# A change to a kernel

A Trainium2 kernel in Tile for eight cores. Each change is traced through the code before it is run; then its result is given, and at the end why.

## The inputs

From the reference program:

~~~python
D_MODEL = 1024
BATCH = 1
SEQ = 1024
DEPTH = 1
MIX_WIDTH = D_MODEL
RET_HEADS = 4
RET_DK = MIX_WIDTH // (2 * RET_HEADS)
RET_DV = MIX_WIDTH // (2 * RET_HEADS)
RET_WIDTH = RET_HEADS * RET_DV
RET_CHUNK = 128
DIFF_HEADS = 4
DIFF_DQK = MIX_WIDTH // (4 * DIFF_HEADS)
DIFF_DV = 2 * DIFF_DQK
DIFF_WIDTH = DIFF_HEADS * DIFF_DV
Q_BLOCK = 128
IN_SPLITS = [RET_HEADS * RET_DK, RET_HEADS * RET_DK, RET_WIDTH, RET_WIDTH,
             DIFF_HEADS * 2 * DIFF_DQK, DIFF_HEADS * 2 * DIFF_DQK, DIFF_WIDTH]
IN_COLS = sum(IN_SPLITS)
IN_OFFSETS = [int(o) for o in np.cumsum(IN_SPLITS)[:-1]]
PEER_HEADS = 8
PEER_TOPK = 16
N_KEYS = 128
N_EXPERTS = N_KEYS * N_KEYS
PEER_DQ = 256
PEER_TOKEN_BLOCK = 128
RMS_EPS = 1e-6
NEG_INF = -1e30
kernel_name = "hybrid_retnet_diffattn_peer"
_drawn_inputs = setup_float32
def setup_float32(seed: int = 0) -> dict:
    key = jax.random.key(0)
    ks = jax.random.split(key, 13)
    f = jnp.float32
    x = jax.random.normal(ks[0], (BATCH, SEQ, D_MODEL), f)
    norm_mix_g = 1.0 + 0.02 * jax.random.normal(ks[1], (DEPTH, D_MODEL), f)
    w_in = jax.random.normal(ks[2], (DEPTH, D_MODEL, IN_COLS), f) * D_MODEL ** -0.5
    diff_lambda = 0.1 * jax.random.normal(ks[3], (DEPTH, 4, DIFF_DQK), f)
    diff_subln_g = 1.0 + 0.02 * jax.random.normal(ks[4], (DEPTH, DIFF_DV), f)
    w_out = jax.random.normal(ks[5], (DEPTH, MIX_WIDTH, D_MODEL), f) * MIX_WIDTH ** -0.5
    norm_ffn_g = 1.0 + 0.02 * jax.random.normal(ks[6], (DEPTH, D_MODEL), f)
    peer_wq = jax.random.normal(ks[7], (DEPTH, D_MODEL, PEER_HEADS * PEER_DQ), f) * D_MODEL ** -0.5
    peer_subkeys = jax.random.normal(ks[8], (DEPTH, PEER_HEADS, 2, N_KEYS, PEER_DQ // 2), f) * (PEER_DQ // 2) ** -0.5
    peer_u = jax.random.normal(ks[9], (DEPTH, N_EXPERTS, D_MODEL), f) * D_MODEL ** -0.5
    peer_v = jax.random.normal(ks[10], (DEPTH, N_EXPERTS, D_MODEL), f) * PEER_TOPK ** -0.5
    final_norm_g = 1.0 + 0.02 * jax.random.normal(ks[11], (D_MODEL,), f)
    return {"x": x, "norm_mix_g": norm_mix_g, "w_in": w_in, "diff_lambda": diff_lambda,
            "diff_subln_g": diff_subln_g, "w_out": w_out, "norm_ffn_g": norm_ffn_g,
            "peer_wq": peer_wq, "peer_subkeys": peer_subkeys, "peer_u": peer_u,
            "peer_v": peer_v, "final_norm_g": final_norm_g}
def setup_float32(seed=0):
    import zlib
    import numpy as np
    out = dict(_drawn_inputs(seed))
    spreads = {}
    factors = {'diff_lambda': 7.069, 'diff_subln_g': 4.006, 'norm_ffn_g': 9.808, 'final_norm_g': 8.041}
    for name, (base, spread) in spreads.items():
        noise = np.random.default_rng([zlib.crc32(name.encode()), seed]).standard_normal(out[name].shape)
        drawn = base * np.exp(spread * noise) if base else spread * noise
        out[name] = __import__('jax').numpy.asarray(drawn.astype(out[name].dtype))
    for name, factor in factors.items():
        out[name] = (out[name] * factor).astype(out[name].dtype)
    return out
def setup_inputs():
    return {k: jnp.asarray(v).astype(jnp.bfloat16) for k, v in setup_float32(0).items()}
~~~

## The kernel

This version passes the check below. Parts that the changes do not touch are left out, as marked.

~~~python
from contextlib import ExitStack
import numpy as np
import ml_dtypes
import concourse.bass as bass
import concourse.tile as tile
from concourse import mybir
from concourse.replica_groups import get_hbm_peer
F32 = mybir.dt.float32
F16 = mybir.dt.float16
BF = mybir.dt.bfloat16
U16 = mybir.dt.uint16
OP = mybir.AluOpType
AF = mybir.ActivationFunctionType
AX = mybir.AxisListType
GROUPS = [list(range(8))]
SEG = [16 // (a + 1) for a in range(16)]
START = np.cumsum([0] + SEG)[:16]
NCAND = sum(SEG)
BIGNEG = -3.0e38
def input_shard_spec():
    return {}
def _tables():
# ... lines 23 to 25 left out
    causal = np.zeros((8, 128, 2, 128), np.float32)
    causT = np.zeros((8, 128, 2, 128), np.float32)
    kpos = np.zeros((8, 2, 1, 512), np.float64)
    for c in range(8):
# ... lines 30 to 34 left out
        for u in range(2):
# ... lines 36 to 38 left out
            causal[c, :, u, :] = np.where(qoff[:, None] >= koff[u][None, :], 0.0, -1e30)
            causT[c, :, u, :] = causal[c, :, u, :].T
            kpos[c, u, 0] = slope * (256 * np.arange(4)[:, None] + koff[u][None, :]).reshape(-1)
    startx = np.broadcast_to(START[1:, None], (15, 16))
    dstartx = np.broadcast_to(np.diff(START)[:, None], (15, 16))
    iota16 = np.broadcast_to(np.arange(16)[:, None], (16, 16))
    dec = np.concatenate([startx.reshape(-1), dstartx.reshape(-1), iota16.reshape(-1)])
    return dict(
        dmask=dmask.astype(np.float16),
        causal=np.stack([causal, causT], 2).astype(ml_dtypes.bfloat16),
        kpos=kpos.astype(np.float16),
        ones=np.ones((128, 128), np.float16),
        idf=np.eye(128).astype(np.float16),
        idb=np.eye(128).astype(ml_dtypes.bfloat16),
        iotax=np.broadcast_to(np.arange(128)[None, :, None], (128, 128, 16)).astype(np.float16),
        dec=np.broadcast_to(dec[None], (128, dec.size)).astype(np.float16),
    )
def kernel(tc, ins, outs):
    nc = tc.nc
    tab = {k: nc.inline_tensor(np.ascontiguousarray(v), name="tab_" + k) for k, v in _tables().items()}
    x, w_in, w_out, wq = ins["x"], ins["w_in"], ins["w_out"], ins["peer_wq"]
    out = outs[0]
    ET = mybir.EngineType
# ... lines 62 to 64 left out
    V, S, G, T = nc.vector, nc.scalar, nc.gpsimd, nc.tensor
    K = 1024
    def xchg(dst, src, stream, rearrange=None, repeat=None):
        with tc.collective(replica_groups=GROUPS, shared_outs=[dst], sems=1, stream=stream) as cc:
            (recv,) = cc.sems
            inc = cc.remote_dma_broadcast_einops(dst, src, remote_sem=recv, rearrange=rearrange, repeat=repeat)
            cc.wait_inc(recv, inc, acquire=[dst])
    with ExitStack() as es:
        cst = es.enter_context(tc.sbuf_pool(name="cst", bufs=1))
        big = es.enter_context(tc.sbuf_pool(name="big", bufs=1))
        sm = es.enter_context(tc.sbuf_pool(name="sm", bufs=3))
        psA = es.enter_context(tc.psum_pool(name="psA", bufs=2))
        psB = es.enter_context(tc.psum_pool(name="psB", bufs=4))
        def bt(shape, dt, off, name):
            return big.tile(shape, dt, offset=int(off), name=name)
        def pa(shape, dt, name):
            return psA.tile(shape, dt, name=name, tag="a")
        def pb(shape, dt, name):
            return psB.tile(shape, dt, name=name, tag="b")
        idf = cst.tile([128, 128], F16, name="idf")
        idb = cst.tile([128, 128], BF, name="idb")
        gmix = cst.tile([128, 8], BF, name="gmix")
        gffn = cst.tile([128, 8], BF, name="gffn")
        xt = [bt([128, 2, 1024], BF, (96 + 4 * q) * K, f"x{q}") for q in range(2)]
        xv = x[0].rearrange("(i e two r) d -> e two r i d", e=2, two=2, r=64)
        def load_x(hf):
            for e in range(2):
                nc.sync.dma_start(
                    out=xt[hf][64 * e:64 * e + 64, :, :],
                    in_=xv[e, bass.ds(spar, 1), :, 2 * hf:2 * hf + 2, :].rearrange("o r i d -> (o r) i d"))
        win = {s: bt([128, 8, 128], BF, (112 + 2 * z) * K, f"win{s}") for z, s in enumerate((1, 5, 0, 4))}
# ... lines 96 to 100 left out
        def load_w(s):
            nc.sync.dma_start(out=wdst[s], in_=wv[s, :, :, bass.ds(shead, 1), :].rearrange("p k o c -> p k (o c)"))
        wrm = cst.tile([128, 1], F32, name="wrm")
        G.memset(wrm[:], 0.0)
        S.activation(out=wrm[:], in_=wrm[:], func=AF.Exp)
# ... lines 106 to 112 left out
        ones = cst.tile([128, 128], F16, name="ones")
        nc.scalar.dma_start(out=ones[:], in_=tab["ones"][:, :])
        kA = [bt([128, 512], F16, (129 + 2 * u) * K, f"kA{u}") for u in range(2)]
        kB = [bt([128, 512], F16, (130 + 2 * u) * K, f"kB{u}") for u in range(2)]
        qA = bt([128, 512], F16, 133 * K, "qA")
        qB = bt([128, 512], F16, 134 * K, "qB")
        for t in kA + [qA]:
            G.memset(t[64:128, :], 0.0)
        for t in kB + [qB]:
            G.memset(t[0:64, :], 0.0)
        G.memset(qA[64:65, :], 1.0)
        G.memset(qB[0:1, :], 1.0)
        for u in range(2):
            G.memset(kA[u][96:97, :], 1.0)
            G.memset(kB[u][32:33, :], 1.0)
        onesb = cst.tile([128, 128], BF, name="onesb")
        G.memset(onesb[:], 1.0)
        negh = cst.tile([128, 16], F32, name="negh")
        G.memset(negh[:], -0.5)
        vv = [bt([128, 4, 2, 130], F16, 138 * K + 2304 * u, f"vv{u}") for u in range(2)]
        G.memset(vv[0][:, :, :, 128:130], 1.0)
        nmw = [cst.tile([128, 128], F16, name=f"nmw{z}") for z in range(4)]
        for z in range(4):
            G.memset(nmw[z][:], 0.0)
        for u in range(2):
            kpsrc = tab["kpos"][bass.ds(spid, 1), u, :, :].rearrange("o p j -> (o p) j")
            nc.sync.dma_start(out=kA[u][64:65, :], in_=kpsrc)
            nc.sync.dma_start(out=kB[u][0:1, :], in_=kpsrc)
        causal = bt([128, 2, 2, 128], BF, 128 * K, "causal")
        nc.sync.dma_start(out=causal[:], in_=tab["causal"][bass.ds(spid, 1), :, :, :, :].rearrange("o p z u j -> (o p) z u j"))
        dmask = bt([128, 2, 4, 128], F16, 126 * K, "dmask")
        nc.sync.dma_start(out=dmask[:], in_=tab["dmask"][bass.ds(spid, 1), :, :, :, :].rearrange("o p u d m -> (o p) u d m"))
        dl = cst.tile([128, 4, 64], BF, name="dl")
        nc.sync.dma_start(out=dl[:], in_=ins["diff_lambda"][0:1, :, :].to_broadcast([128, 4, 64]))
        gsub = cst.tile([128, 128], BF, name="gsub")
        nc.sync.dma_start(out=gsub[:], in_=ins["diff_subln_g"][0:1, :].to_broadcast([128, 128]))
        nc.sync.dma_start(out=gffn[:], in_=ins["norm_ffn_g"][0].rearrange("(k p) -> p k", p=128), allow_slow_non_contiguous=True)
        gmf = cst.tile([128, 8], F32, name="gmf")
        V.tensor_copy(out=gmf[:], in_=gmix[:])
        def pow_rstd(dst, n):
            G.tensor_tensor(out=dst, in0=dst, in1=negh[0:n, 0:dst.shape[1]], op=OP.pow)
        ss4 = cst.tile([128, 4], F32, name="ss4")
        rs4 = cst.tile([128, 4], F32, name="rs4")
        rs4h = cst.tile([128, 4], F32, name="rs4h")
        xT = bt([128, 8, 512], F16, 145 * K, "xT")
        rB = bt([128, 512], F32, 165 * K, "rB")
        def xpose(hf):
            ps = [pb([128, 4, 2, 128], BF, f"pt{hf}{z}") for z in range(2)]
            for j in range(2):
                for kt in range(8):
                    T.transpose(ps[kt // 4][:, kt % 4, j, :], xt[hf][:, j, kt * 128:(kt + 1) * 128], idb[:])
            for kt in range(8):
                dst = xT[:, kt, hf * 256:(hf + 1) * 256].rearrange("p (j m) -> p j m", j=2)
                if kt % 2 == 0:
                    V.tensor_scalar(out=dst, in0=ps[kt // 4][:, kt % 4, :, :], scalar1=gmf[:, kt:kt + 1], scalar2=None, op0=OP.mult)
                else:
                    S.activation(out=dst, in_=ps[kt // 4][:, kt % 4, :, :], func=AF.Copy, scale=gmf[:, kt:kt + 1])
        def norms():
            for j in range(4):
                src = xt[j // 2][:, j % 2, :]
                junk = bt([128, 1024], BF, (167 + 2 * (j % 2)) * K, f"junk{j}")
                if j % 2:
                    S.activation(out=junk[:], in_=src, func=AF.Square, accum_out=ss4[:, j:j + 1])
                else:
                    V.scalar_tensor_tensor(out=junk[:], in0=src, scalar=1.0, in1=src, op0=OP.mult, op1=OP.mult, accum_out=ss4[:, j:j + 1])
            V.tensor_scalar(out=rs4[:], in0=ss4[:], scalar1=1.0 / 1024, scalar2=1e-6, op0=OP.mult, op1=OP.add)
            pow_rstd(rs4[:], 128)
            V.tensor_scalar(out=rs4h[:], in0=rs4[:], scalar1=0.5, scalar2=None, op0=OP.mult)
            pr = pb([128, 4, 128], F32, "prB")
            for j in range(4):
                dg = sm.tile([128, 128], F16, name="dg", bufs=2)
                V.tensor_scalar(out=dg[:], in0=idf[:], scalar1=rs4[:, j:j + 1], scalar2=None, op0=OP.mult)
                T.matmul(pr[:, j, :], ones[:], dg[:], start=True, stop=True)
            S.activation(out=rB[:], in_=pr[:].rearrange("p j m -> p (j m)"), func=AF.Copy)
# ... lines 187 to 189 left out
        def proj(s):
            ps = pb([128, 512], F32, "pp")
            for kt in range(8):
                T.matmul(ps[:], win[s][:, kt, :], xT[:, kt, :], start=kt == 0, stop=kt == 7)
            if s == 1:
                V.tensor_tensor(out=kr[0][:], in0=ps[:], in1=rB[:], op=OP.mult)
            elif s == 0:
                V.tensor_tensor(out=qr[:], in0=ps[:], in1=rB[:], op=OP.mult)
            elif s == 5:
                V.tensor_tensor(out=kA[0][0:64, :], in0=ps[0:64, :], in1=rB[0:64, :], op=OP.mult)
                V.tensor_tensor(out=kB[0][64:128, :], in0=ps[64:128, :], in1=rB[64:128, :], op=OP.mult)
            else:
                V.scalar_tensor_tensor(out=qA[0:64, :], in0=ps[0:64, :], scalar=0.125, in1=rB[0:64, :], op0=OP.mult, op1=OP.mult)
                V.scalar_tensor_tensor(out=qB[64:128, :], in0=ps[64:128, :], scalar=0.125, in1=rB[64:128, :], op0=OP.mult, op1=OP.mult)
        def proj_vg(b):
            ps = pb([128, 384], F32, "pp")
            for kt in range(8):
                T.matmul(ps[:], xT[:, kt, b * 128:(b + 1) * 128], wvg[:, kt, :, :].rearrange("p s c -> p (s c)"), start=kt == 0, stop=kt == 7)
            vlast = S.activation(out=vv[0][:, b, :, 0:128], in_=ps[:, 0:256].rearrange("p (s c) -> p s c", s=2), func=AF.Copy, scale=rs4[:, b:b + 1])
            th = sm.tile([128, 128], F32, name="th", bufs=2)
            rg = sm.tile([128, 128], F32, name="rg", bufs=2)
            S.activation(out=th[:], in_=ps[:, 256:384], func=AF.Tanh, scale=rs4h[:, b:b + 1])
            V.tensor_scalar(out=rg[:], in0=ps[:, 256:384], scalar1=rs4[:, b:b + 1], scalar2=None, op0=OP.mult)
            V.scalar_tensor_tensor(out=sil[:, b, :], in0=th[:], scalar=1.0, in1=rg[:], op0=OP.add, op1=OP.mult)
            return vlast
        ysend = bt([128, 8, 2, 64], F16, 161 * K, "ysend")
        yrecv = bt([128, 2, 8, 64], F16, 163 * K, "yrecv")
        nlam = cst.tile([128, 1], F32, name="nlam")
        gsf = cst.tile([128, 128], F32, name="gsf")
        PT, smk = {}, {}
        halves = ((qA, kA, 96), (qB, kB, 32))
        def blk(i):
            return slice(i * 128, (i + 1) * 128)
        def att_max(i):
            n = i + 1
            for q_, k_, row in halves:
                ps = pa([128, 2, 512], F32, "psS")
                for u in range(2):
                    if i:
                        T.matmul(ps[:, u, 0:i * 128], q_[:, blk(i)], k_[u][:, 0:i * 128], start=True, stop=True)
                    T.matmul(ps[:, u, blk(i)], q_[:, blk(i)], k_[u][:, blk(i)], start=True, stop=False)
                    T.matmul(ps[:, u, blk(i)], idb[:], causal[:, 0, u, :], start=False, stop=True)
                with nc.allow_low_precision("row max rounded to fp16"):
                    V.tensor_reduce(out=nmw[i][:, row:row + 1], in_=ps[:, :, 0:n * 128], axis=AX.XY, op=OP.max, negate=True)
        def att_exp(i):
            n = i + 1
            pn = pb([128, 128], F32, "pn")
            T.matmul(pn[:], nmw[i][:], idf[:], start=True, stop=True)
            V.tensor_copy(out=qA[96:97, blk(i)], in_=pn[96:97, :])
            S.activation(out=qB[32:33, blk(i)], in_=pn[32:33, :], func=AF.Copy)
            for z, (q_, k_, row) in enumerate(halves):
                ps = pa([128, 2, 4, 128], F32, "psT")
                for u in range(2):
                    for kb in range(n):
                        T.matmul(ps[:, u, kb, :], k_[u][:, blk(kb)], q_[:, blk(i)], start=True, stop=kb != i)
                        if kb == i:
                            T.matmul(ps[:, u, kb, :], idb[:], causal[:, 1, u, :], start=False, stop=True)
                PT[i, z] = bt([128, 2, 4, 128], F16, (96 + 4 * i + 2 * z) * K, f"PT{i}{z}")
                S.activation(out=PT[i, z][:, :, 0:n, :], in_=ps[:, :, 0:n, :], func=AF.Exp)
        def att_ret(i):
            n = i + 1
            smk[i] = bt([128, 2, 4, 128], F16, (145 + 2 * i) * K, f"smk{i}")
            for u in range(2):
                ps = pb([128, 4, 128], F32, "pr")
                for kb in range(n):
                    T.matmul(ps[:, kb, :], kr[u][:, blk(kb)], qr[:, blk(i)], start=True, stop=True)
                V.tensor_tensor(out=smk[i][:, u, 0:n, :], in0=ps[:, 0:n, :], in1=dmask[:, u, 3 - i:4, :], op=OP.mult)
        po = {}
        def att_av(i):
            if i % 2:
                t = pa([128, 2, 512], F32, "po")
                po[i], po[i - 1] = t[:, 0, 0:390].rearrange("p (z d) -> p z d", z=3), t[:, 1, 0:390].rearrange("p (z d) -> p z d", z=3)
            kbs = [(u, kb) for u in range(2) for kb in range(i + 1)]
            for z in range(3):
                w = 128 if z == 0 else 129
                for t, (u, kb) in enumerate(kbs):
                    lhs = smk[i] if z == 0 else PT[i, z - 1]
                    T.matmul(po[i][:, z, 0:w], lhs[:, u, kb, :], vv[u][:, kb, min(z, 1), 0:w], start=t == 0, stop=t == len(kbs) - 1)
        def att_norm(g):
            ss = sm.tile([128, 2, 2], F32, name="ssy", bufs=2)
            rs = sm.tile([128, 4], F32, name="rsy", bufs=2)
            rs3 = rs[:].rearrange("p (z j) -> p z j", z=2)
            dys = []
            for j in range(2):
                i = 2 * g + j
                jk = sm.tile([128, 128], F16, name="jk", bufs=2)
                S.activation(out=jk[:], in_=po[i][:, 0, 0:128], func=AF.Square, accum_out=ss[:, 0, j:j + 1])
                rz = sm.tile([128, 2], F32, name="rz")
                V.reciprocal(out=rz[:].unsqueeze(2), in_=po[i][:, 1:3, 128:129])
                V.tensor_tensor(out=rz[:, 1:2], in0=rz[:, 1:2], in1=nlam[:], op=OP.mult)
                dy = sm.tile([128, 128], F32, name="dy", bufs=4)
                V.tensor_scalar(out=dy[:], in0=po[i][:, 1, 0:128], scalar1=rz[:, 0:1], scalar2=None, op0=OP.mult)
                V.scalar_tensor_tensor(out=dy[:], in0=po[i][:, 2, 0:128], scalar=rz[:, 1:2], in1=dy[:], op0=OP.mult, op1=OP.add)
                jk2 = sm.tile([128, 128], F16, name="jk", bufs=2)
                S.activation(out=jk2[:], in_=dy[:], func=AF.Square, accum_out=ss[:, 1, j:j + 1])
                dys.append(dy)
            V.tensor_scalar(out=rs3[:, 0, :], in0=ss[:, 0, :], scalar1=4.0 / 128, scalar2=4e-6, op0=OP.mult, op1=OP.add)
            V.tensor_scalar(out=rs3[:, 1, :], in0=ss[:, 1, :], scalar1=1.0 / 128, scalar2=1e-6, op0=OP.mult, op1=OP.add)
            pow_rstd(rs[:], 128)
            yy = sm.tile([128, 2, 2, 128], F16, name="yy", bufs=2)
            for j in range(2):
                i = 2 * g + j
                V.scalar_tensor_tensor(out=yy[:, 0, j, :], in0=po[i][:, 0, 0:128], scalar=rs3[:, 0, j:j + 1], in1=sil[:, i, :], op0=OP.mult, op1=OP.mult)
                V.scalar_tensor_tensor(out=yy[:, 1, j, :], in0=dys[j][:], scalar=rs3[:, 1, j:j + 1], in1=gsf[:], op0=OP.mult, op1=OP.mult)
            return yy
        def att_yT(g, yy):
            pty = pb([128, 2, 2, 128], F16, "pty")
            for k in range(2):
                for j in range(2):
                    T.transpose(pty[:, k, j, :], yy[:, k, j, :], idf[:])
            V.tensor_copy(out=ysend[:, 4 * g:4 * g + 4, :, :].rearrange("p (j s) k m -> p k j s m", j=2), in_=pty[:].rearrange("p k j (s m) -> p k j s m", s=2))
        uT = [bt([128, 8, 128], BF, 2 * K * (e + 4), f"uT{e}") for e in range(16)]
        uview = ins["peer_u"][0]
        un = {}
        def load_u(e1):
            un[e1] = bt([128, 1024], BF, ((155, 157, 159, 171, 173, 175, 177, 179, 181)[e1 % 9]) * K, f"un{e1}")
            return nc.sync.dma_start(out=un[e1][:], in_=uview[bass.ds(spid * 2048 + e1 * 128, 128), :])
        def upose(e1):
            pt = pb([128, 8, 128], BF, "pu")
            for kt in range(8):
                T.transpose(pt[:, kt, :], un[e1][:, kt * 128:(kt + 1) * 128], idb[:])
            if e1 % 2:
                S.activation(out=uT[e1][:], in_=pt[:], func=AF.Copy)
            else:
                V.tensor_copy(out=uT[e1][:], in_=pt[:])
        lp = bt([128, 2, 64], F32, 183 * K, "lp")
        lsum = sm.tile([128, 2], F32, name="lsum")
        lex = sm.tile([128, 2], F32, name="lex")
        dl4 = dl[:].rearrange("p (a b) d -> p a b d", b=2)
        V.tensor_tensor(out=lp[:], in0=dl4[:, :, 0, :], in1=dl4[:, :, 1, :], op=OP.mult)
        V.tensor_reduce(out=lsum[:], in_=lp[:], axis=AX.X, op=OP.add)
        S.activation(out=lex[:], in_=lsum[:], func=AF.Exp)
        V.scalar_tensor_tensor(out=nlam[:], in0=lex[:, 1:2], scalar=-0.2, in1=lex[:, 0:1], op0=OP.add, op1=OP.subtract)
        V.tensor_scalar(out=gsf[:], in0=gsub[:], scalar1=0.8, scalar2=None, op0=OP.mult)
        gnl = cst.tile([128, 8], BF, name="gnl")
        nc.sync.dma_start(out=gnl[:], in_=ins["final_norm_g"][:].rearrange("(k p) -> p k", p=128), allow_slow_non_contiguous=True)
        gnf = cst.tile([128, 8], F32, name="gnf")
        V.tensor_copy(out=gnf[:], in_=gnl[:])
        gff = cst.tile([128, 8], F32, name="gff")
        V.tensor_copy(out=gff[:], in_=gffn[:])
        xpose(0)
        xpose(1)
        norms()
        proj(1)
        proj(5)
        proj(4)
        proj(0)
        ups = iter(range(16))
        def up(k=1):
            for _ in range(k):
                upose(next(ups))
        def after_v(inst):
            tc.add_manual_dep(inst.ins, vdone.ins.name, mybir.DependencyInfo(mybir.DependencyClass.Sync, mybir.DependencyReason.DATA), reason="bulk loads follow the key/value exchange")
        for e1 in range(4):
            load_u(e1)
        remote = [(kr[1][:], kr[0][:]), (kA[1][0:64, :], kA[0][0:64, :]), (kB[1][64:128, :], kB[0][64:128, :]), (vv[1][:], vv[0][:])]
        with tc.collective(replica_groups=GROUPS, shared_outs=[d for d, _ in remote], sems=4, stream="kv") as cc, tc.manual_schedule(engines={ET.PE, ET.SP}):
            vdone = [proj_vg(0), proj_vg(1), proj_vg(2), proj_vg(3)][-1]
            for arm in tc.SwitchCoreId([ET.Pool], n=128):
                peer = get_hbm_peer(arm.pa)
                for (d, s_), sem in zip(remote, cc.sems):
                    cc.remote_dma(d, s_, remote_sem=sem, pid=peer.peer_pid, routing_id=peer.peer_routing_id, dma_engine_mask=peer.peer_dma_mask)
            for (d, s_), sem in zip(remote, cc.sems):
                cc.wait_inc(sem, 16, acquire=[d])
            after_v(load_u(4))
            for e1 in range(5, 9):
                load_u(e1)
            wo = bt([128, 8, 1024], BF, 72 * K, "wo")
            wov = w_out[0].rearrange("(k p) d -> p k d", p=128)
            for q in range(4):
                nc.sync.dma_start(out=wo[:, 2 * q:2 * q + 2, :], in_=wov[:, 2 * q:2 * q + 2, :])
            skn = bt([128, 16, 128], BF, 88 * K, "skn")
            skT = bt([128, 16, 128], BF, 92 * K, "skT")
            nc.sync.dma_start(out=skn[:], in_=ins["peer_subkeys"][0].rearrange("h s k d -> k (h s) d"))
            wqs = bt([128, 8, 2048], BF, 40 * K, "wqs")
            def load_q(kt):
                nc.sync.dma_start(out=wqs[:, kt, :], in_=wq[0, kt * 128:(kt + 1) * 128, :])
            att_max(3)
            att_exp(3)
            att_max(2)
            att_ret(3)
            up()
            load_u(9)
            att_exp(2)
            att_max(1)
            att_ret(2)
            up()
            load_u(10)
            load_q(0)
            att_exp(1)
            att_max(0)
            att_ret(1)
            up()
            load_u(11)
            load_q(1)
            att_av(3)
            att_exp(0)
            att_ret(0)
            up()
            load_u(12)
            load_q(2)
            att_av(2)
            yy1 = att_norm(1)
            up()
            load_u(13)
            load_q(3)
            att_av(1)
            att_av(0)
            yy0 = att_norm(0)
            up()
            load_u(14)
            load_q(4)
            up()
            load_u(15)
            load_q(5)
            load_q(6)
            load_q(7)
            att_yT(1, yy1)
            up(2)
            att_yT(0, yy0)
        xown = bt([128, 1024], BF, 153 * K, "xown")
        nc.sync.dma_start(out=xown[:], in_=x[0, bass.ds(spid * 128, 128), :])
        vt = [bt([128, 1024], BF, 2 * K * e, f"v{e}") for e in range(16)]
        def load_v(e1):
            nc.sync.dma_start(out=vt[e1][:], in_=ins["peer_v"][0][bass.ds(spid * 2048 + e1 * 128, 128), :])
        for e1 in range(4):
            load_v(e1)
        xchg(yrecv[:], ysend[:], "y", rearrange="R p S k m -> S p k R m")
        def skpose():
            for q in range(2):
                pt = pb([128, 8, 128], BF, "pu")
                for kt in range(8):
                    T.transpose(pt[:, kt, :], skn[:, q * 8 + kt, :], idb[:])
                V.tensor_copy(out=skT[:, q * 8:q * 8 + 8, :], in_=pt[:])
        with tc.manual_schedule(engines={ET.PE}):
# ... lines 425 to 428 left out
            sx = sm.tile([128, 2], F32, name="sx", bufs=1)
# ... lines 430 to 439 left out
            rx = sm.tile([128, 1], F32, name="rx", bufs=1)
# ... lines 441 to 443 left out
            dgx = sm.tile([128, 128], F16, name="dg", bufs=2)
            V.tensor_scalar(out=dgx[:], in0=idf[:], scalar1=rx[:], scalar2=None, op0=OP.mult)
            xnT = cst.tile([128, 8, 128], F16, name="xnT")
# ... lines 447 to 456 left out
            def q_mm(g):
                ps = pb([128, 4, 128], F32, "pq")
                for j in range(4):
                    hs = g * 4 + j
                    for kt in range(8):
                        T.matmul(ps[:, j, :], wqs[:, kt, hs * 128:(hs + 1) * 128], xnT[:, kt, :], start=kt == 0, stop=kt == 7)
                V.tensor_copy(out=qT[:, g * 4:g * 4 + 4, :], in_=ps[:])
            def s_mm(g):
                ps2 = pb([128, 4, 128], F32, "pq")
                for j in range(4):
                    hs = g * 4 + j
                    T.matmul(ps2[:, j, :], qT[:, hs, :], skT[:, hs, :], start=True, stop=True)
                S.activation(out=Sc[:, g * 4:g * 4 + 4, :], in_=ps2[:], func=AF.Copy)
# ... lines 470 to 483 left out
            idxs = cst.tile([128, 16, 16], U16, name="idxs")
            cand = bt([128, 8, NCAND], F32, 181 * K, "cand")
            ctop = cst.tile([128, 8, 16], F32, name="ctop")
            cpos = cst.tile([128, 8, 16], U16, name="cpos")
            W3 = cst.tile([128, 3, 8, 16], F16, name="W3")
            WT = cst.tile([128, 3, 128], F16, name="WT")
            def topk():
                for hs in range(16):
                    S2 = sm.tile([128, 128], F32, name="S2", bufs=2)
# ... lines 493 to 497 left out
                idf16 = sm.tile([128, 16, 16], F16, name="idf16", bufs=1)
# ... lines 499 to 509 left out
                for h in range(8):
                    c2 = sm.tile([128, NCAND], F32, name="c2", bufs=2)
# ... lines 512 to 516 left out
                ce = sm.tile([128, 8, 16], F32, name="ce", bufs=1)
                V.tensor_tensor(out=ce[:], in0=ctop[:], in1=ctop[:, :, 0:1].to_broadcast([128, 8, 16]), op=OP.subtract)
                S.activation(out=ce[:], in_=ce[:], func=AF.Exp)
                csum = sm.tile([128, 8], F32, name="csum", bufs=1)
                V.tensor_reduce(out=csum[:], in_=ce[:], axis=AX.X, op=OP.add)
                crec = sm.tile([128, 8], F32, name="crec", bufs=1)
                V.reciprocal(out=crec[:], in_=csum[:])
                V.tensor_tensor(out=W3[:, 0, :, :], in0=ce[:], in1=crec[:].unsqueeze(2).to_broadcast([128, 8, 16]), op=OP.mult)
                pf = sm.tile([128, 8, 16], F16, name="pf", bufs=1)
                V.tensor_copy(out=pf[:], in_=cpos[:])
                d1 = sm.tile([128, 8, 15], F16, name="d1", bufs=1)
# ... lines 528 to 533 left out
                bsum = sm.tile([128, 8, 16], F16, name="bsum", bufs=1)
                isum = sm.tile([128, 8, 16], F16, name="isum", bufs=1)
                def b4(ap, n):
                    return ap.unsqueeze(1).to_broadcast([128, 8, n, 16])
# ... lines 538 to 548 left out
            def wpose():
                ptw = pb([128, 3, 128], F16, "ptw")
                for q in range(3):
                    T.transpose(ptw[:, q, :], W3[:, q, :, :].rearrange("p h k -> p (h k)"), idf[:])
                V.tensor_copy(out=WT[:], in_=ptw[:])
            act = bt([128, 8, 16, 128], F16, 112 * K, "act")
            def u_mm(e1):
                for hf in range(2):
                    ps = pb([128, 512], F32, "pact")
                    for kt in range(8):
                        T.matmul(ps[:], uT[e1][:, kt, :], xall[:, :, kt, hf * 64:(hf + 1) * 64], start=kt == 0, stop=kt == 7)
                    S.activation(
                        out=act[:, 4 * hf:4 * hf + 4, e1, :].rearrange("p i (r t) -> p i r t", t=16),
                        in_=ps[:].rearrange("p (r i t) -> p i r t", r=8, i=4), func=AF.Gelu)
                if e1 + 4 < 16:
                    load_v(e1 + 4)
# ... lines 565 to 570 left out
            def g_mm(i):
                tsl = slice(16 * i, 16 * i + 16)
                def bc(q):
                    return WT[:, q, tsl].unsqueeze(1).to_broadcast([128, 128, 16])
                A, B = oh[0][i % 2], oh[1][i % 2]
# ... lines 576 to 586 left out
                inc = cc.remote_dma_broadcast_einops(gdst[i][:], gs[i][:], remote_sem=cc.sems[i], rearrange="R p S e t -> S p R e t")
                cc.wait_inc(cc.sems[i], inc, acquire=[gdst[i][:]])
            def v_mm(i):
                for eh in range(2):
# ... lines 591 to 594 left out
                for db in range(8):
# ... lines 596 to 604 left out
                    if db == 5 and i:
                        r_sum(i - 1)
                cc = cc_[0]
                inc = cc.remote_dma_broadcast_einops(orecv[i][:], os_[:], remote_sem=cc.sems[8 + i], rearrange="R p S k t -> S p R k t")
                cc.wait_inc(cc.sems[8 + i], inc, acquire=[orecv[i][:]])
            fin = {}
            def r_sum(i):
                o = (100 + 4 * (i % 3)) * K
                a1 = bt([128, 4, 128], F16, o, f"a1_{i}")
                a2 = bt([128, 2, 128], F16, o + 1024, f"a2_{i}")
                ft = bt([128, 8, 16], F32, o + 1536, f"ft{i}")
                fg = bt([128, 8, 16], F32, o + 2048, f"fg{i}")
                sq = bt([128, 8, 16], BF, o + 2560, f"sq{i}")
                rv = orecv[i][:].rearrange("p r k t -> p r (k t)")
                V.tensor_tensor(out=a1[:], in0=rv[:, 0:4, :], in1=rv[:, 4:8, :], op=OP.add)
                V.tensor_tensor(out=a2[:], in0=a1[:, 0:2, :], in1=a1[:, 2:4, :], op=OP.add)
                V.tensor_tensor(out=fg[:], in0=a2[:, 0, :].rearrange("p (k t) -> p k t", t=16), in1=x2T[:, :, 16 * i:16 * i + 16], op=OP.add)
                V.tensor_tensor(out=ft[:], in0=a2[:, 1, :].rearrange("p (k t) -> p k t", t=16), in1=fg[:], op=OP.add)
                S.activation(out=sq[:], in_=ft[:], func=AF.Square)
                V.tensor_tensor(out=fg[:], in0=ft[:], in1=gnf[:].unsqueeze(2).to_broadcast([128, 8, 16]), op=OP.mult)
                pss = pb([128, 16], F32, "pss")
                for k in range(8):
                    T.matmul(pss[:], onesb[:], sq[:, k, :], start=k == 0, stop=k == 7)
                rf = sm.tile([128, 16], F32, name="rf", bufs=2)
                V.tensor_scalar(out=rf[:], in0=pss[:], scalar1=1.0 / 1024, scalar2=1e-6, op0=OP.mult, op1=OP.add)
                G.tensor_tensor(out=rf[:], in0=rf[:], in1=negh[:], op=OP.pow)
                fs = bt([128, 16, 8], BF, o + 2816, f"fs{i}")
                V.tensor_tensor(out=fs[:].rearrange("p t k -> p k t"), in0=fg[:], in1=rf[:].unsqueeze(1).to_broadcast([128, 8, 16]), op=OP.mult)
                fin[i] = fs
            def r_out(i):
                o = (100 + 4 * (i % 3)) * K
                pft = pb([128, 128], BF, "pft")
                T.transpose(pft[:], fin[i][:].rearrange("p t k -> p (t k)"), idb[:])
                fo = bt([128, 128], BF, o + 3072, f"fo{i}")
                V.tensor_copy(out=fo[:], in_=pft[:])
                cc = cc_[0]
                inc = cc.remote_dma_broadcast_einops(frecv[i][:], fo[:], remote_sem=cc.sems[16 + i], repeat="R p c -> S p R c")
                cc.wait_inc(cc.sems[16 + i], inc, acquire=[frecv[i][:]])
                nc.sync.dma_start(out=oview[i], in_=frecv[i][:])
            u_mm(0)
            s_mm(3)
            topk()
            for e1 in range(1, 11):
                u_mm(e1)
            wpose()
            u_mm(11)
# ... lines 651 to 665 left out
~~~

## The check

Each version is built for the chip and then run in the instruction-level simulator with its race detector on. The run must end, and the outputs must be finite and agree with the reference within bounds. A version can fail by a data race, a semaphore race, a deadlock, NaN or inf, wrong values, a read of memory that it has not written, or a refusal by the build. The simulator fills memory that was never written with NaN and refuses most reads of bytes that still belong to an earlier tile. Tile gives a tile its slot at its first write; tiles of one tag take their slots in the order in which the code first writes them, while other ready work may be reordered; a deadlock over slots is found when the kernel is built. The race detector takes semaphore waits and drains, with what follows from them, as order. Queue order serves between TensorE's matmuls and transposes, except in the row-tile case below; on another engine it does not order a compute instruction's write after an earlier compute instruction's read, whatever the distance. It also counts as data races, when nothing orders them, two engines on one PSUM bank and 32-partition quadrant, reads included; two matmuls from different row tiles of one tiling mode into one bank and quadrant; and two Pool instructions in which different Q7 cores both read or both write the same 16 partitions, the cores being counted from each operand's start partition. A wait on an engine's compute instruction covers its earlier compute instructions. Most reads of SBUF or PSUM bytes last written under another tensor's name are refused, padding included.

## Change 1, to the kernel above

~~~diff
--- before.py
+++ after.py
@@ -47,6 +47,7 @@
         dmask=dmask.astype(np.float16),
         causal=np.stack([causal, causT], 2).astype(ml_dtypes.bfloat16),
         kpos=kpos.astype(np.float16),
+        blk8=(m[:, None] // 8 == m[None, :] // 8).astype(np.float32),
         ones=np.ones((128, 128), np.float16),
         idf=np.eye(128).astype(np.float16),
         idb=np.eye(128).astype(ml_dtypes.bfloat16),
@@ -73,14 +74,14 @@
         cst = es.enter_context(tc.sbuf_pool(name="cst", bufs=1))
         big = es.enter_context(tc.sbuf_pool(name="big", bufs=1))
         sm = es.enter_context(tc.sbuf_pool(name="sm", bufs=3))
-        psA = es.enter_context(tc.psum_pool(name="psA", bufs=2))
-        psB = es.enter_context(tc.psum_pool(name="psB", bufs=4))
+        ph = ExitStack()
+        pools = [ph.enter_context(tc.psum_pool(name="psA1", bufs=3)), ph.enter_context(tc.psum_pool(name="psB1", bufs=2))]
         def bt(shape, dt, off, name):
             return big.tile(shape, dt, offset=int(off), name=name)
         def pa(shape, dt, name):
-            return psA.tile(shape, dt, name=name, tag="a")
+            return pools[0].tile(shape, dt, name=name, tag="a")
         def pb(shape, dt, name):
-            return psB.tile(shape, dt, name=name, tag="b")
+            return pools[1].tile(shape, dt, name=name, tag="b")
         idf = cst.tile([128, 128], F16, name="idf")
         idb = cst.tile([128, 128], BF, name="idb")
         gmix = cst.tile([128, 8], BF, name="gmix")
@@ -125,15 +126,14 @@
         for u in range(2):
             G.memset(kA[u][96:97, :], 1.0)
             G.memset(kB[u][32:33, :], 1.0)
-        onesb = cst.tile([128, 128], BF, name="onesb")
-        G.memset(onesb[:], 1.0)
         negh = cst.tile([128, 16], F32, name="negh")
         G.memset(negh[:], -0.5)
         vv = [bt([128, 4, 2, 130], F16, 138 * K + 2304 * u, f"vv{u}") for u in range(2)]
         G.memset(vv[0][:, :, :, 128:130], 1.0)
-        nmw = [cst.tile([128, 128], F16, name=f"nmw{z}") for z in range(4)]
-        for z in range(4):
-            G.memset(nmw[z][:], 0.0)
+        nmw = [[bt([128, 128], F16, 183 * K + 1024 + 256 * (4 * z + i), f"nmw{z}{i}") for i in range(4)] for z in range(2)]
+        for z in range(2):
+            for i in range(4):
+                G.memset(nmw[z][i][:], 0.0)
         for u in range(2):
             kpsrc = tab["kpos"][bass.ds(spid, 1), u, :, :].rearrange("o p j -> (o p) j")
             nc.sync.dma_start(out=kA[u][64:65, :], in_=kpsrc)
@@ -157,16 +157,16 @@
         xT = bt([128, 8, 512], F16, 145 * K, "xT")
         rB = bt([128, 512], F32, 165 * K, "rB")
         def xpose(hf):
-            ps = [pb([128, 4, 2, 128], BF, f"pt{hf}{z}") for z in range(2)]
+            ps = pa([128, 8, 2, 128], BF, f"pt{hf}")
             for j in range(2):
                 for kt in range(8):
-                    T.transpose(ps[kt // 4][:, kt % 4, j, :], xt[hf][:, j, kt * 128:(kt + 1) * 128], idb[:])
+                    T.transpose(ps[:, kt, j, :], xt[hf][:, j, kt * 128:(kt + 1) * 128], idb[:])
             for kt in range(8):
                 dst = xT[:, kt, hf * 256:(hf + 1) * 256].rearrange("p (j m) -> p j m", j=2)
                 if kt % 2 == 0:
-                    V.tensor_scalar(out=dst, in0=ps[kt // 4][:, kt % 4, :, :], scalar1=gmf[:, kt:kt + 1], scalar2=None, op0=OP.mult)
+                    V.tensor_scalar(out=dst, in0=ps[:, kt, :, :], scalar1=gmf[:, kt:kt + 1], scalar2=None, op0=OP.mult)
                 else:
-                    S.activation(out=dst, in_=ps[kt // 4][:, kt % 4, :, :], func=AF.Copy, scale=gmf[:, kt:kt + 1])
+                    S.activation(out=dst, in_=ps[:, kt, :, :], func=AF.Copy, scale=gmf[:, kt:kt + 1])
         def norms():
             for j in range(4):
                 src = xt[j // 2][:, j % 2, :]
@@ -197,7 +197,7 @@
                 V.tensor_tensor(out=qr[:], in0=ps[:], in1=rB[:], op=OP.mult)
             elif s == 5:
                 V.tensor_tensor(out=kA[0][0:64, :], in0=ps[0:64, :], in1=rB[0:64, :], op=OP.mult)
-                V.tensor_tensor(out=kB[0][64:128, :], in0=ps[64:128, :], in1=rB[64:128, :], op=OP.mult)
+                return V.tensor_tensor(out=kB[0][64:128, :], in0=ps[64:128, :], in1=rB[64:128, :], op=OP.mult)
             else:
                 V.scalar_tensor_tensor(out=qA[0:64, :], in0=ps[0:64, :], scalar=0.125, in1=rB[0:64, :], op0=OP.mult, op1=OP.mult)
                 V.scalar_tensor_tensor(out=qB[64:128, :], in0=ps[64:128, :], scalar=0.125, in1=rB[64:128, :], op0=OP.mult, op1=OP.mult)
@@ -220,32 +220,31 @@
         halves = ((qA, kA, 96), (qB, kB, 32))
         def blk(i):
             return slice(i * 128, (i + 1) * 128)
-        def att_max(i):
+        def att_max(i, z):
             n = i + 1
-            for q_, k_, row in halves:
-                ps = pa([128, 2, 512], F32, "psS")
-                for u in range(2):
-                    if i:
-                        T.matmul(ps[:, u, 0:i * 128], q_[:, blk(i)], k_[u][:, 0:i * 128], start=True, stop=True)
-                    T.matmul(ps[:, u, blk(i)], q_[:, blk(i)], k_[u][:, blk(i)], start=True, stop=False)
-                    T.matmul(ps[:, u, blk(i)], idb[:], causal[:, 0, u, :], start=False, stop=True)
-                with nc.allow_low_precision("row max rounded to fp16"):
-                    V.tensor_reduce(out=nmw[i][:, row:row + 1], in_=ps[:, :, 0:n * 128], axis=AX.XY, op=OP.max, negate=True)
-        def att_exp(i):
+            q_, k_, row = halves[z]
+            ps = pa([128, 2, 512], F32, "psS")
+            for u in range(2):
+                if i:
+                    T.matmul(ps[:, u, 0:i * 128], q_[:, blk(i)], k_[u][:, 0:i * 128], start=True, stop=True)
+                T.matmul(ps[:, u, blk(i)], q_[:, blk(i)], k_[u][:, blk(i)], start=True, stop=False)
+                T.matmul(ps[:, u, blk(i)], idb[:], causal[:, 0, u, :], start=False, stop=True)
+            with nc.allow_low_precision("row max rounded to fp16"):
+                V.tensor_reduce(out=nmw[z][i][:, row:row + 1], in_=ps[:, :, 0:n * 128], axis=AX.XY, op=OP.max, negate=True)
+        def att_exp(i, z):
             n = i + 1
+            q_, k_, row = halves[z]
             pn = pb([128, 128], F32, "pn")
-            T.matmul(pn[:], nmw[i][:], idf[:], start=True, stop=True)
-            V.tensor_copy(out=qA[96:97, blk(i)], in_=pn[96:97, :])
-            S.activation(out=qB[32:33, blk(i)], in_=pn[32:33, :], func=AF.Copy)
-            for z, (q_, k_, row) in enumerate(halves):
-                ps = pa([128, 2, 4, 128], F32, "psT")
-                for u in range(2):
-                    for kb in range(n):
-                        T.matmul(ps[:, u, kb, :], k_[u][:, blk(kb)], q_[:, blk(i)], start=True, stop=kb != i)
-                        if kb == i:
-                            T.matmul(ps[:, u, kb, :], idb[:], causal[:, 1, u, :], start=False, stop=True)
-                PT[i, z] = bt([128, 2, 4, 128], F16, (96 + 4 * i + 2 * z) * K, f"PT{i}{z}")
-                S.activation(out=PT[i, z][:, :, 0:n, :], in_=ps[:, :, 0:n, :], func=AF.Exp)
+            T.matmul(pn[:], nmw[z][i][:], idf[:], start=True, stop=True)
+            S.activation(out=q_[row:row + 1, blk(i)], in_=pn[row:row + 1, :], func=AF.Copy)
+            ps = pa([128, 2, 4, 128], F32, "psT")
+            for u in range(2):
+                for kb in range(n):
+                    T.matmul(ps[:, u, kb, :], k_[u][:, blk(kb)], q_[:, blk(i)], start=True, stop=kb != i)
+                    if kb == i:
+                        T.matmul(ps[:, u, kb, :], idb[:], causal[:, 1, u, :], start=False, stop=True)
+            PT[i, z] = bt([128, 2, 4, 128], F16, (96 + 4 * i + 2 * z) * K, f"PT{i}{z}")
+            S.activation(out=PT[i, z][:, :, 0:n, :], in_=ps[:, :, 0:n, :], func=AF.Exp)
         def att_ret(i):
             n = i + 1
             smk[i] = bt([128, 2, 4, 128], F16, (145 + 2 * i) * K, f"smk{i}")
@@ -321,92 +320,112 @@
         S.activation(out=lex[:], in_=lsum[:], func=AF.Exp)
         V.scalar_tensor_tensor(out=nlam[:], in0=lex[:, 1:2], scalar=-0.2, in1=lex[:, 0:1], op0=OP.add, op1=OP.subtract)
         V.tensor_scalar(out=gsf[:], in0=gsub[:], scalar1=0.8, scalar2=None, op0=OP.mult)
-        gnl = cst.tile([128, 8], BF, name="gnl")
-        nc.sync.dma_start(out=gnl[:], in_=ins["final_norm_g"][:].rearrange("(k p) -> p k", p=128), allow_slow_non_contiguous=True)
-        gnf = cst.tile([128, 8], F32, name="gnf")
-        V.tensor_copy(out=gnf[:], in_=gnl[:])
+        gfp = cst.tile([128, 128], BF, name="gfp")
+        for t in range(16):
+            nc.scalar.dma_start(out=gfp[8 * t:8 * t + 8, :], in_=ins["final_norm_g"][:].rearrange("(k c) -> k c", k=8))
+        blk8 = cst.tile([128, 128], F32, name="blk8")
+        nc.scalar.dma_start(out=blk8[:], in_=tab["blk8"][:, :])
         gff = cst.tile([128, 8], F32, name="gff")
         V.tensor_copy(out=gff[:], in_=gffn[:])
         xpose(0)
         xpose(1)
         norms()
         proj(1)
-        proj(5)
+        kdone = proj(5)
         proj(4)
         proj(0)
         ups = iter(range(16))
         def up(k=1):
             for _ in range(k):
                 upose(next(ups))
-        def after_v(inst):
-            tc.add_manual_dep(inst.ins, vdone.ins.name, mybir.DependencyInfo(mybir.DependencyClass.Sync, mybir.DependencyReason.DATA), reason="bulk loads follow the key/value exchange")
-        for e1 in range(4):
-            load_u(e1)
+        def after(inst, dep):
+            tc.add_manual_dep(inst.ins, dep.ins.name, mybir.DependencyInfo(mybir.DependencyClass.Sync, mybir.DependencyReason.DATA), reason="bulk loads follow the key/value exchange")
         remote = [(kr[1][:], kr[0][:]), (kA[1][0:64, :], kA[0][0:64, :]), (kB[1][64:128, :], kB[0][64:128, :]), (vv[1][:], vv[0][:])]
-        with tc.collective(replica_groups=GROUPS, shared_outs=[d for d, _ in remote], sems=4, stream="kv") as cc, tc.manual_schedule(engines={ET.PE, ET.SP}):
-            vdone = [proj_vg(0), proj_vg(1), proj_vg(2), proj_vg(3)][-1]
-            for arm in tc.SwitchCoreId([ET.Pool], n=128):
-                peer = get_hbm_peer(arm.pa)
-                for (d, s_), sem in zip(remote, cc.sems):
-                    cc.remote_dma(d, s_, remote_sem=sem, pid=peer.peer_pid, routing_id=peer.peer_routing_id, dma_engine_mask=peer.peer_dma_mask)
-            for (d, s_), sem in zip(remote, cc.sems):
-                cc.wait_inc(sem, 16, acquire=[d])
-            after_v(load_u(4))
-            for e1 in range(5, 9):
+        with tc.manual_schedule(engines={ET.PE, ET.SP}):
+            after(load_u(0), kdone)
+            for e1 in range(1, 9):
                 load_u(e1)
             wo = bt([128, 8, 1024], BF, 72 * K, "wo")
             wov = w_out[0].rearrange("(k p) d -> p k d", p=128)
-            for q in range(4):
-                nc.sync.dma_start(out=wo[:, 2 * q:2 * q + 2, :], in_=wov[:, 2 * q:2 * q + 2, :])
             skn = bt([128, 16, 128], BF, 88 * K, "skn")
             skT = bt([128, 16, 128], BF, 92 * K, "skT")
-            nc.sync.dma_start(out=skn[:], in_=ins["peer_subkeys"][0].rearrange("h s k d -> k (h s) d"))
             wqs = bt([128, 8, 2048], BF, 40 * K, "wqs")
             def load_q(kt):
                 nc.sync.dma_start(out=wqs[:, kt, :], in_=wq[0, kt * 128:(kt + 1) * 128, :])
-            att_max(3)
-            att_exp(3)
-            att_max(2)
-            att_ret(3)
+            with tc.collective(replica_groups=GROUPS, shared_outs=[d for d, _ in remote], sems=4, stream="kv") as cc:
+                proj_vg(0)
+                for arm in tc.SwitchCoreId([ET.Pool], n=128):
+                    peer = get_hbm_peer(arm.pa)
+                    for (d, s_), sem in zip(remote[:3], cc.sems):
+                        cc.remote_dma(d, s_, remote_sem=sem, pid=peer.peer_pid, routing_id=peer.peer_routing_id, dma_engine_mask=peer.peer_dma_mask)
+                for (d, s_), sem in zip(remote[:3], cc.sems):
+                    cc.wait_inc(sem, 16, acquire=[d])
+                att_max(3, 0)
+                att_max(3, 1)
+                proj_vg(1)
+                att_max(2, 0)
+                att_exp(3, 0)
+                att_max(2, 1)
+                att_exp(3, 1)
+                proj_vg(2)
+                att_ret(3)
+                att_max(1, 0)
+                att_exp(2, 0)
+                vdone = proj_vg(3)
+                for arm in tc.SwitchCoreId([ET.Pool], n=128):
+                    peer = get_hbm_peer(arm.pa)
+                    cc.remote_dma(vv[1][:], vv[0][:], remote_sem=cc.sems[3], pid=peer.peer_pid, routing_id=peer.peer_routing_id, dma_engine_mask=peer.peer_dma_mask)
+                cc.wait_inc(cc.sems[3], 16, acquire=[vv[1][:]])
+            for q in range(4):
+                ld = nc.sync.dma_start(out=wo[:, 2 * q:2 * q + 2, :], in_=wov[:, 2 * q:2 * q + 2, :])
+                if q == 0:
+                    after(ld, vdone)
+            nc.sync.dma_start(out=skn[:], in_=ins["peer_subkeys"][0].rearrange("h s k d -> k (h s) d"))
+            att_max(1, 1)
+            att_exp(2, 1)
+            att_ret(2)
             up()
             load_u(9)
-            att_exp(2)
-            att_max(1)
-            att_ret(2)
+            load_q(0)
+            att_max(0, 0)
+            att_exp(1, 0)
+            att_max(0, 1)
+            att_exp(1, 1)
+            att_ret(1)
             up()
             load_u(10)
-            load_q(0)
-            att_exp(1)
-            att_max(0)
-            att_ret(1)
+            load_q(1)
+            att_exp(0, 0)
+            att_ret(0)
             up()
             load_u(11)
-            load_q(1)
-            att_av(3)
-            att_exp(0)
-            att_ret(0)
+            load_q(2)
+            att_exp(0, 1)
             up()
             load_u(12)
-            load_q(2)
+            load_q(3)
+            att_av(3)
             att_av(2)
             yy1 = att_norm(1)
             up()
             load_u(13)
-            load_q(3)
+            load_q(4)
             att_av(1)
             att_av(0)
             yy0 = att_norm(0)
             up()
             load_u(14)
-            load_q(4)
+            load_q(5)
             up()
             load_u(15)
-            load_q(5)
             load_q(6)
             load_q(7)
             att_yT(1, yy1)
             up(2)
             att_yT(0, yy0)
+            ph.close()
+            pools[0] = es.enter_context(tc.psum_pool(name="psA", bufs=2))
+            pools[1] = es.enter_context(tc.psum_pool(name="psB", bufs=4))
         xown = bt([128, 1024], BF, 153 * K, "xown")
         nc.sync.dma_start(out=xown[:], in_=x[0, bass.ds(spid * 128, 128), :])
         vt = [bt([128, 1024], BF, 2 * K * e, f"v{e}") for e in range(16)]
@@ -612,31 +631,29 @@
                 o = (100 + 4 * (i % 3)) * K
                 a1 = bt([128, 4, 128], F16, o, f"a1_{i}")
                 a2 = bt([128, 2, 128], F16, o + 1024, f"a2_{i}")
-                ft = bt([128, 8, 16], F32, o + 1536, f"ft{i}")
+                ft = bt([128, 16, 8], F16, o + 1536, f"ft{i}")
                 fg = bt([128, 8, 16], F32, o + 2048, f"fg{i}")
-                sq = bt([128, 8, 16], BF, o + 2560, f"sq{i}")
                 rv = orecv[i][:].rearrange("p r k t -> p r (k t)")
                 V.tensor_tensor(out=a1[:], in0=rv[:, 0:4, :], in1=rv[:, 4:8, :], op=OP.add)
                 V.tensor_tensor(out=a2[:], in0=a1[:, 0:2, :], in1=a1[:, 2:4, :], op=OP.add)
                 V.tensor_tensor(out=fg[:], in0=a2[:, 0, :].rearrange("p (k t) -> p k t", t=16), in1=x2T[:, :, 16 * i:16 * i + 16], op=OP.add)
-                V.tensor_tensor(out=ft[:], in0=a2[:, 1, :].rearrange("p (k t) -> p k t", t=16), in1=fg[:], op=OP.add)
-                S.activation(out=sq[:], in_=ft[:], func=AF.Square)
-                V.tensor_tensor(out=fg[:], in0=ft[:], in1=gnf[:].unsqueeze(2).to_broadcast([128, 8, 16]), op=OP.mult)
-                pss = pb([128, 16], F32, "pss")
-                for k in range(8):
-                    T.matmul(pss[:], onesb[:], sq[:, k, :], start=k == 0, stop=k == 7)
-                rf = sm.tile([128, 16], F32, name="rf", bufs=2)
-                V.tensor_scalar(out=rf[:], in0=pss[:], scalar1=1.0 / 1024, scalar2=1e-6, op0=OP.mult, op1=OP.add)
-                G.tensor_tensor(out=rf[:], in0=rf[:], in1=negh[:], op=OP.pow)
-                fs = bt([128, 16, 8], BF, o + 2816, f"fs{i}")
-                V.tensor_tensor(out=fs[:].rearrange("p t k -> p k t"), in0=fg[:], in1=rf[:].unsqueeze(1).to_broadcast([128, 8, 16]), op=OP.mult)
-                fin[i] = fs
+                V.tensor_tensor(out=ft[:].rearrange("p t k -> p k t"), in0=a2[:, 1, :].rearrange("p (k t) -> p k t", t=16), in1=fg[:], op=OP.add)
+                pft = pb([128, 128], F16, "pft")
+                T.transpose(pft[:], ft[:].rearrange("p t k -> p (t k)"), idf[:])
+                sf = sm.tile([128, 1], F32, name="sf", bufs=2)
+                jf = bt([128, 128], F16, o + 2560, f"jf{i}")
+                S.activation(out=jf[:], in_=pft[:], func=AF.Square, accum_out=sf[:])
+                fin[i] = (pft, sf)
             def r_out(i):
                 o = (100 + 4 * (i % 3)) * K
-                pft = pb([128, 128], BF, "pft")
-                T.transpose(pft[:], fin[i][:].rearrange("p t k -> p (t k)"), idb[:])
+                pft, sf = fin[i]
+                pss = pb([128, 1], F32, "pss")
+                T.matmul(pss[:], blk8[:], sf[:], start=True, stop=True)
+                rf = sm.tile([128, 1], F32, name="rf", bufs=2)
+                V.tensor_scalar(out=rf[:], in0=pss[:], scalar1=1.0 / 1024, scalar2=1e-6, op0=OP.mult, op1=OP.add)
+                pow_rstd(rf[:], 128)
                 fo = bt([128, 128], BF, o + 3072, f"fo{i}")
-                V.tensor_copy(out=fo[:], in_=pft[:])
+                V.scalar_tensor_tensor(out=fo[:], in0=pft[:], scalar=rf[:], in1=gfp[:], op0=OP.mult, op1=OP.mult)
                 cc = cc_[0]
                 inc = cc.remote_dma_broadcast_einops(frecv[i][:], fo[:], remote_sem=cc.sems[16 + i], repeat="R p c -> S p R c")
                 cc.wait_inc(cc.sems[16 + i], inc, acquire=[frecv[i][:]])
~~~

### Trace

1. The hunks in order.
 - `_tables` gains `blk8`, fp32 [128,128], built from `m`.
 - psA/psB (2 and 4 buffers) become psA1/psB1 (3 and 2) on a separate stack `ph`; `pa`/`pb` index `pools`.
 - `onesb` goes; `nmw` becomes eight 256-byte tiles in `big` from 183K+1024.
 - `xpose` uses one `pa` tile.
 - `proj(5)` returns its last write.
 - `att_max` and `att_exp` take `z`.
 - `gnl`/`gnf` go; `gfp` and `blk8` arrive on the scalar queue.
 - The kv collective is split: three sends, then vv. The load order changes, and the pools are swapped at the end.
 - `r_sum`/`r_out`: transpose first, sum of squares by the `blk8` matmul.

2. PSUM space. `pa` [128,2,512] F32 is 4096 bytes, two banks. Before: 2·2+4·1 = 8 banks. Phase one: 3·2+2·1 = 8. After `ph.close()`: 8 again. The new `xpose` tile [128,8,2,128] BF is 8·2·128·2 = 4096 bytes, two banks; kt 0..3 fill bank 0 (512 bytes each) and kt 4..7 bank 1, so no transpose crosses a bank. Vector reads even kt and Scalar odd kt of one bank: does that collide? Both are in one tensor, and Tile serialises same-bank pairs of two engines within a tensor. The old tiles held the same four kt per bank, so the reads meet the same ordering.

3. The `nmw` bytes. Offsets run from 183K+1024 to 183K+1024+2048 = 186K. `lp` is [128,2,64] F32 = 512 bytes at 183K, ending at 183K+512. `un` at 181K is 2048 bytes, ending at 183K. `cand` starts at 181K with NCAND = 16+8+5+4+3+2+2+2+8 = 50: 8·50·4 = 1600 bytes, below 183K. Hidden tiles may lie near 183K–186K; `big` tracks overlapping offsets as tile releases, so a later tile waits for the last reader. Is 186K inside the partition? About 208 KiB is usable, shared with the other pools. Removed from `cst`: `onesb` 256, four nmw 1024, gnl 16, gnf 32. Added: `gfp` 256, `blk8` 512. `big` may grow by up to 2.5K less what hidden tiles already cover; hidden tiles make the total impossible to form.

4. Contents of `nmw[z][i]`. A memset zeroes all 128 columns, then `tensor_reduce` writes only column `row`. `T.matmul(pn[:], nmw[z][i][:], idf[:])` gives out = nmw.T, so row 96 (z=0) or 32 (z=1) holds the negated maxima. The splitting per z stops the z=0 read from depending on the z=1 write. The Scalar copy reads `pn[96:97]` into `qA[96:97]`; both start at 96, a quadrant start. qA row 96 was zero from `t[64:128]`, and `att_max` reads it as zero times kA's one. For i=3, `att_max(3,0)` precedes `att_exp(3,0)` in text; `att_exp` writes only block 3 of row 96. `att_max(2,0)` uses block 2, still zero. Good. For every i the max precedes the exp: (1,0) before exp(1,0), (1,1) before (1,1), (0,0) and (0,1) likewise. Values stand.

5. Slots under manual PE order. psB1 has two. Order: proj_vg(0) pp; then pp(1); exp(3,0) pn; exp(3,1) pn; pp(2); att_ret(3) two pr; pn; pp(3). Each is released by Vector/Scalar readers needing only earlier PE work, so a third allocation waits on earlier consumers alone. psA1 has three: psS30, psS31, psS20, psT30, psS21, psT31, and so on; each psS or psT tile is released by a reduce or an Exp. PT[3,0] at 96K+12K = 108K overlaps xt (96K–104K)? No; PT[0] and PT[1] reuse xt. What does PT[3,0] wait for beyond its matmuls? 108K–112K holds nothing shown as live. PT[0,0] at 96K waits on xt readers, `xpose` and `norms`, all earlier.
 `smk[i]` is at (145+2i)K over xT (145K–153K). `smk[3]` sits at 151K, bytes of xT kt 6,7. Its write must wait for the release of xT, last read by proj_vg(3). Here `att_ret(3)` now comes before `proj_vg(3)` in the PE order. Is this a deadlock?

6. That question followed through. xT = [128,8,512] F16 at 145K is 8192 bytes, 145K to 153K, one tile. `smk3` covers 151K+[0,2048), inside it. In `att_ret(3)`, `smk[i]` is first written by the Vector multiply on psB slot "pr". The order in the new text is proj_vg(2), att_ret(3), att_max(1,0), att_exp(2,0), `vdone = proj_vg(3)`. proj_vg(3) reads xT[:, kt, 384:512], every kt. So smk3's tile needs xT released, and the release depends on all accessors of xT, proj_vg(3)'s matmuls among them. Those matmuls need psB slot: pr(u=0) and pr(u=1) take the two psB1 slots and are freed only by the Vector multiplies into smk3. Next on PE comes att_max(1,0) (psA), then att_exp(2,0), whose `pn` is a psB tile. It needs a slot from a pr tile, freed by the multiply, which waits for xT, which waits for proj_vg(3), which sits behind `pn` on the manually ordered PE. The cycle closes: pr slot → smk3 write → xT release → proj_vg(3) → PE order → pn → pr slot.

7. Can anything open it? If the allocation at offset were not tied to release, the multiply would write 151K while proj_vg(3) still needs kt 6,7 of xT; that would be a clobber and not a pass. Is the xT offset redefined? The printed `xT = bt([128, 8, 512], F16, 145 * K, "xT")` and the `smk` line are both unchanged, and neither is in a gap. In the old order all four proj_vg calls preceded any `att_ret`, so xT was dead. Could proj_vg(3) be hoisted? `tc.manual_schedule(engines={ET.PE, ET.SP})` keeps PE in written order. With four psB slots the chain would ease only if pn and pp found free ones; here bufs=2, and both are the pr tiles.
 One count: before the prs, slots hold pp(1), pn, pn, pp(2), all freed by their own readers. The two prs then hold both slots.

8. Remaining places, briefly. `load_u(0..3)` at 155K,157K,159K,171K: 171K is past junk's end at 167K+4K = 171K; no clash. `sf` [128,1] F32 by `blk8` F32 matmul sums partitions in groups of eight: partition p = 8t+k, so each token's eight pieces sum, provided `m` is arange(128) (line left out). `gfp[8t+k, c]` = g[128k+c], matching the transpose output. `pft` is F16 PSUM from F16 input, as a transpose requires. `pow_rstd(rf[:],128)` uses `negh[0:128,0:1]`. `scalar=rf[:]` is fp32. The two sends split by sems 0..2 and 3, each waited at 16 once. vv[1] is read only in `att_av`, after the wait. None of these is part of the slot cycle.

9. Weighing. The finding in steps 5 and 6 rests wholly on printed lines: smk3 overlies xT while proj_vg(3) still reads xT, with two psB slots both held by `pr`. It holds on every schedule, since PE is in manual order, and a slot cycle is found when the kernel is built. A clobbered-read failure would be the alternative only if the placement did not wait. The forecast is a deadlock.

Verdict before the run: it deadlocks (chance of passing: 5 in 100).

### Result

The version deadlocked.

~~~text
concourse.bass_interp.DeadlockException: Deadlock detected!
Tile dec_1778 (needed by I-1779, InstDMACopy from kernel.py::499) is waiting for a slot of tag 'offset=187008 bytes=1472 bufs=1 align_bytes=32' of pool 'big' (bufs=1); live tiles on the bytes of that tag's free slots: nmw00_164, un8_388.
Tile iotax_1780 (needed by I-1781, InstDMACopy from kernel.py::501) is waiting for a slot of tag 'offset=188544 bytes=4096 bufs=1 align_bytes=32' of pool 'big' (bufs=1); live tiles on the bytes of that tag's free slots: nmw00_164, nmw01_165, nmw02_166, nmw10_168, nmw11_169, nmw12_170.
Tile smk3_894 (needed by I-900, InstTensorTensor from kernel.py::255) is waiting for a slot of tag 'offset=154624 bytes=2048 bufs=1 align_bytes=32' of pool 'big' (bufs=1); live tiles on the bytes of that tag's free slots: xT_198.
Tile pn_915 (needed by I-916, InstMatmult from kernel.py::238) is waiting for a slot of tag 'b' of pool 'psB1' (bufs=2); all of that tag's slots are held by pr_895, pr_901.
If the tiles on a line above must be live at the same time, raise bufs= for their tag or give some of them another tag.
If tiles on the same bytes must be live at the same time, give one of them other bytes, for example with offset= or a larger ring window.
Core 0, ins I-917, InstActivation from kernel.py::239 deadlocked waiting for instruction I-916, InstMatmult from kernel.py::238 to complete in instruction I-917
Core 0, ins I-919, InstMatmult from kernel.py::243 deadlocked waiting for instruction I-917, InstActivation from kernel.py::239 to complete in instruction I-919
Core 0, ins I-919, InstMatmult from kernel.py::243 deadlocked waiting for instruction I-916, InstMatmult from kernel.py::238 to start in instruction I-919
Core 0, ins I-920, InstMatmult from kernel.py::243 deadlocked waiting for instruction I-917, InstActivation from kernel.py::239 to complete in instruction I-920
[cut]
~~~

## Trying a fix

Steps 5 and 6 found this. `smk3_894` waits for `xT_198`; `pn_915` waits because `pr_895` and `pr_901` hold both `b` slots of `psB1`. `dec_1778` and `iotax_1780` merely queue behind uses not reached. One cure is to let `att_ret(3)` follow `proj_vg(3)`, the last reader of `xT`.

~~~diff
--- before.py
+++ after.py
@@ -369,8 +369,8 @@
                 att_exp(3, 1)
                 proj_vg(2)
-                att_ret(3)
                 att_max(1, 0)
                 att_exp(2, 0)
                 vdone = proj_vg(3)
+                att_ret(3)
                 for arm in tc.SwitchCoreId([ET.Pool], n=128):
                     peer = get_hbm_peer(arm.pa)
~~~

The last `xT` matmul now precedes both `pr` tiles in PE order, so the multiplies into `smk3` can run and free the two slots before the next `pn`. `vdone`, the split exchange and every bank count stay. No max or exp moves relative to another. What remains is a fault the deadlock hid: `pft` kept from `r_sum` to `r_out`, the pool swap, the left-out tail, or fp16 rounding in `ft`. Chance of passing: 77 in 100.

The patched version passed the check.

The run confirms that with `att_ret(3)` after `proj_vg(3)` the version builds and passes the check; it was not run on a chip. The patch cures the fault. It gives up one piece of the new interleaving, the retention scores of block 3 before the last projection, and keeps the rest. Issuing `proj_vg(3)` straight after `proj_vg(2)`, ahead of `att_ret(3)`, would also open the loop in the code, but no run tested it.

## Why change 1 failed

The deciding rule comes from Tile's placement by offset: a tile's first write waits for the last use of the tiles written earlier on its bytes. The use waited for may stand later in a manually ordered stream, so long as the stream can reach it without the waiting write. Here it could not: on PE the `pn` matmul of `att_exp(2, 0)` stands before `proj_vg(3)`, and it needs a `b` slot that only the multiplies into `smk3` free.

The earlier kernel issued all four `proj_vg` calls before any `att_ret`, so `xT` could be released without waiting on any `smk` tile.

On a chip. The build stops while the instructions are being ordered, so no program exists and nothing reaches a chip.

The trace in hindsight. The forecast was right, and by the real cause: step 6 decided it, and the patched version passed with that order alone mended.

Step 5 is false in one sentence: "each is released by Vector/Scalar readers needing only earlier PE work", as it says of the psB1 tiles. The two `pr` tiles are released by multiplies into `smk3`, which wait for `proj_vg(3)`, later in PE order. Steps 5 and 6 themselves go on to find this.

Step 3 guessed at hidden tiles near 183K, and the message shows two, `dec` and `iotax`, over the `nmw` bytes. Step 8's `blk8` finding rests on the left-out `m`; the passing run bears out the values it gives.

To carry over. When a change moves work earlier in a manually ordered engine's stream, check whether any tile it first writes is placed on the bytes of a tile that later work on that engine still reads, and whether the PSUM slots it holds meanwhile are needed before that read.
